# A change to a kernel

A Trainium2 kernel in Tile. Each change is traced through the code before it is run; then its result is given, and at the end why.

## The inputs

From the reference program:

~~~python
D_MODEL = 1024
BATCH = 1
SEQ = 512
DEPTH = 2
GRID_W = 64
CTX_LEN = 256
HEAD_DIM = 128
N_HEADS = D_MODEL // HEAD_DIM
N_KV_HEADS = N_HEADS // 4
Q_GROUP = N_HEADS // N_KV_HEADS
Q_BLOCK = 128
ATTN_SCALE = HEAD_DIM ** -0.5
ROPE_THETA = 10000.0
ROPE_PAIRS = HEAD_DIM // 4
CONV_WIDTH = 31
CONV_CH = D_MODEL
POOL_WINDOWS = (2, 4, 8, 16)
POOL_GROUPS = len(POOL_WINDOWS)
POOL_CH = D_MODEL
POOL_GROUP_CH = POOL_CH // POOL_GROUPS
N_BRANCH = 3
D_FF = 2816
FFN_CONV_WIDTH = 3
N_MOD = 6
ATTN_W = N_HEADS * HEAD_DIM
KV_W = N_KV_HEADS * HEAD_DIM
Q_END = ATTN_W
K_END = Q_END + KV_W
V_END = K_END + KV_W
CONV_END = V_END + 2 * CONV_CH
POOL_END = CONV_END + POOL_CH
D_IN = POOL_END + N_BRANCH * D_MODEL
DEEPNORM_ALPHA = (2 * DEPTH) ** 0.25
DEEPNORM_BETA = (8 * DEPTH) ** -0.25
LN_EPS = 1e-5
RMS_EPS = 1e-6
PLE_DIM = 256
EPS = 1e-6
MLA_HEADS = 4
MLA_Q_RANK = 384
MLA_KV_RANK = 256
MLA_NOPE = 128
MLA_ROPE = 64
MLA_V = 128
MLA_WIDTH = MLA_HEADS * MLA_V
GLA_HEADS = 4
def setup_inputs(seed=0):
    out = dict(first_inputs(seed))
    for name, value in second_inputs(seed + 1).items():
        if name != "x":
            out[name + "_2"] = value
    return out
def setup_inputs(seed=0):
    import zlib
    import numpy as np
    out = dict(_drawn_inputs(seed))
    spreads = {}
    factors = {'ctx': 8.0,
     'c_ctx': 5.424,
     'b_ada': 4.355,
     'b_in': 8.0,
     'q_gain': 8.0,
     'k_gain': 8.0,
     'conv_dw_b': 8.0,
     'conv_ln_g': 8.0,
     'conv_ln_b': 8.0,
     'conv_pw_b': 8.0,
     'pool_scale': 6.181,
     'b_out': 7.228,
     'ffn_dw_b': 8.0,
     'ln_mix_2': 2.744,
     'mla_q_norm_2': 8.0,
     'mla_kv_norm_2': 8.0,
     'gla_b_gate_fwd_2': 3.775,
     'gla_b_gate_bwd_2': 3.639,
     'gla_out_norm_2': 5.497,
     'ple_norm_2': 200.0,
     'final_norm_2': 21.588}
    for name, (base, spread) in spreads.items():
        noise = np.random.default_rng([zlib.crc32(name.encode()), seed]).standard_normal(out[name].shape)
        drawn = base * np.exp(spread * noise) if base else spread * noise
        out[name] = jnp.asarray(drawn.astype(out[name].dtype))
    for name, factor in factors.items():
        out[name] = (out[name] * factor).astype(out[name].dtype)
    return out
~~~

## The kernel

This version passes the check below. Parts that the changes do not touch are left out, as marked.

~~~python
import itertools
from contextlib import ExitStack
import numpy as np
import concourse.bass as bass
import concourse.tile as tile
from concourse import mybir
from concourse.masks import make_identity
F32 = mybir.dt.float32
F32R = mybir.dt.float32r
I32 = mybir.dt.int32
U32 = mybir.dt.uint32
AF = mybir.ActivationFunctionType
ALU = mybir.AluOpType
AX = mybir.AxisListType
PSUM = bass.MemoryType.PSUM
DRAM = bass.MemoryType.DRAM
P = 128
D = 1024
KT = 8
SEQ = 512
CTX = 256
NTOK = SEQ + CTX
# ... lines 23 to 40 left out
COLS2 = [("ln_mix", 8), ("q_norm", 3), ("kv_norm", 2), ("gate_b", 4), ("out_norm", 1), ("ple_norm", 8)]
# ... lines 42 to 52 left out
        t = self.pieces[k // self.kp][i]
        o = (k % self.kp) * self.mc
        return t[:, o + c0:o + c1]
    def hi(self, k, c0, c1):
        return self.part(0, k, c0, c1)
    def lo(self, k, c0, c1):
        return self.part(1, k, c0, c1)
# ... lines 60 to 66 stand in the diff
    nfirst = (1, 3)
    nrings = (dict(T=12, N="T", Q="T", W=5, U="W", E="X", P="A", KV="A", H="A"),
# ... lines 69 to 74 stand in the diff
        self.es, self.tc, self.nc, self.a = es, tc, tc.nc, a
        nc = self.nc
        self.n_w, self.npt, self.nps = 0, 0, 0
        self.cst = es.enter_context(tc.tile_pool(name="cst", bufs=1))
        self.wp = es.enter_context(tc.tile_pool(name="wp", bufs=1))
        self.xp = es.enter_context(tc.tile_pool(name="xp", bufs=1))
        self.dr = es.enter_context(tc.tile_pool(name="dr", bufs=1, space=DRAM))
        self.uid = 0
        self.cols2 = []
        for l in range(DEPTH):
            t = self.cst.tile([P, NCOL2], F32, name=f"cols2{l}")
            nc.sync.dma_start(t, a["cols2"][l])
            self.cols2.append(t)
# ... lines 88 to 92 left out
        self.ones = c.tile([P, P], F32, name="ones")
        nc.vector.memset(self.ones, 1.0)
        self.cmean = c.tile([P, P], F32, name="cmean")
        nc.vector.memset(self.cmean, 1.0 / 32)
    def nm(self, s):
        self.uid += 1
        return f"{s}{self.uid}"
    def al(self, role, dt=F32):
        pool, tag, bufs, w = self.roles[role]
        return pool.tile([P, w], dt, tag=tag, bufs=bufs, name=self.nm(tag))
    def A(self, dt=F32):
        return self.al("A", dt)
    def B(self, dt=F32):
        return self.al("B", dt)
    def T(self, dt=F32):
        return self.al("T", dt)[:, :SEQ]
    def U(self, dt=F32):
        return self.al("U", dt)
    def G(self, dt=F32):
        return self.al("G", dt)
    def X(self, dt=F32):
        return self.al("X", dt)
    def S(self, n=16, dt=F32, tag="small"):
        return self.cst.tile([P, 16], dt, tag=tag, bufs=24, name=self.nm("s"))[:, :n]
    def ps(self, tag="pp"):
# ... lines 118 to 120 left out
        return pool.tile([P, w], F32, tag=tag, bufs=bufs, name=self.nm(tag))
    def ps2(self, *tags):
        self.nps += 1
        return self.ps(tags[self.nps % len(tags)])
    def rings(self, l, p):
        width = dict(N=512, Q=512, T=512, W=(816, 512)[l], U=(816, 544)[l], E=NTOK, P=NTOK, KV=NTOK, H=(NTOK, 512)[l])
        for r, n in self.nrings[l].items():
            self.roles[r] = self.roles[n] if isinstance(n, str) else (p, r, n, width[r])
    def wload(self, src, kt, mc):
        nc = self.nc
        self.pump()
        kp = min(kt, 1024 // mc)
        pieces = []
        for k0 in range(0, kt, kp):
            n = min(kp, kt - k0) * mc
            raw = self.wp.tile([P, 1024], F32, tag="wr", bufs=self.NWR, name=self.nm("wr"))
            hi = self.wp.tile([P, 1024], F32R, tag="wh", bufs=self.NWH, name=self.nm("wh"))
            lo = self.wp.tile([P, 1024], F32R, tag="wl", bufs=self.NWH, name=self.nm("wl"))
            with self.tc.high_priority(offset=self.wprio):
                nc.sync.dma_start(raw[:, :n].rearrange("p (k m) -> p k m", m=mc), src[:, k0:k0 + n // mc, :])
                nc.scalar.copy(hi[:, :n], raw[:, :n])
                self.n_w += 1
                eng = nc.gpsimd if self.n_w % 8 < self.wshare else nc.vector
                eng.tensor_tensor(lo[:, :n], raw[:, :n], hi[:, :n].bitcast(F32), ALU.subtract)
            pieces.append((hi, lo))
        return W(pieces, kp, mc)
    def mm(self, out, l, r, start, stop):
        self.nc.tensor.matmul(out, l, r, start=start, stop=stop)
    def proj(self, ps, w, m0, m1, xs, segs, ks=None, start=True, stop=True):
        ks = list(range(len(xs))) if ks is None else ks
        for i, k in enumerate(ks):
            xh, xl = xs[k] if isinstance(xs, list) else xs[k]
            first, last = start and i == 0, stop and i == len(ks) - 1
            wh, wl = w.hi(i, m0, m1), w.lo(i, m0, m1)
            for c0, n in segs:
                self.mm(ps[:m1 - m0, c0:c0 + n], wh, xh[:, c0:c0 + n], first, False)
# ... lines 157 to 184 left out
        s1 = self.ps("st")
# ... lines 186 to 188 left out
        mb = self.ps("st")
# ... lines 190 to 194 left out
    def inv_rms(self, ys, n, d, eps, tmp, out=None):
        nc = self.nc
        s2 = self.ps("st")
# ... lines 198 to 208 left out
        pv = self.ps("st")
# ... lines 210 to 217 left out
    def ln_tile(self, r, n, tag="st"):
        rb = self.ps(tag)
# ... lines 220 to 226 left out
    def split(self, hi, lo, t):
        self.nc.scalar.copy(hi, t)
        self.nc.vector.tensor_tensor(lo, t, hi.bitcast(F32), ALU.subtract)
# ... lines 230 to 245 left out
    def ada_step(self, l, chunks, k, st, raw):
        nc = self.nc
        nj = len(chunks)
        if k == 0:
            if l not in self.mods:
                self.mods[l] = self.c1.tile([P, 48, 2], F32, name=f"mods{l}")
            st["acc"] = self.c1.tile([P, 512], F32, tag="adac", bufs=1, name=self.nm("adac"))
        ps, cp = self.ps("ada"), st["acc"]
# ... lines 254 to 266 left out
        for j, ch in enumerate(chunks):
            src = pt[:, :512].rearrange("p (q x) -> p q x", q=4)[:, :, 32 * j:32 * j + 2]
# ... lines 269 to 275 left out
    def affine_mod(self, l, ms, mt, g=None, b=None):
        v = self.nc.vector
        G = self.c1.tile([P, 8, 2], F32, tag="aff", bufs=8, name=self.nm("G"))
# ... lines 279 to 282 left out
        bb = b.unsqueeze(2).broadcast_to([P, 8, 2])
# ... lines 284 to 294 left out
        for src in ("rope_cos", "rope_sin"):
# ... lines 296 to 301 left out
    def norm_rope(self, ps, pvw, brow, nh, tp, tab, ss):
        nc = self.nc
        n = 2 * nh * P
        C, S, g = tab
# ... lines 306 to 312 left out
        if tp < 2:
# ... lines 314 to 316 left out
            sv = S.rearrange("p (t d) -> p t d", t=4)[:, 2 * tp:2 * tp + 2].unsqueeze(2).broadcast_to([P, 2, nh, P])
# ... lines 318 to 325 left out
    def tok_proj(self, ps, w, xs, c0, m0=0):
# ... lines 327 to 334 left out
    def kv(self, l, j, toks, out):
# ... lines 336 to 342 left out
        ss = self.S(6)
# ... lines 344 to 368 left out
    def qproj(self, l, hp, toks, tab, ntp, out):
# ... lines 370 to 373 left out
        ss = self.S(12)
# ... lines 375 to 402 left out
    def softmax(self, ps, n, sc, out):
        nc = self.nc
        nm = self.S(1, tag="sx")
# ... lines 406 to 408 left out
        sm = self.S(1, tag="sx")
# ... lines 410 to 412 left out
        nc.scalar.activation(out, out, AF.Copy, scale=rs)
    def head(self, l, h, ntp, out):
# ... lines 415 to 417 left out
        th = out["gate", h // 2][h % 2]
        hd = h % 2
        m = self.X()
        bv = self.col(l, "b_v")[:, h // 4:h // 4 + 1]
        for tp in range(ntp):
# ... lines 423 to 427 left out
                ps = self.ps("ps")
# ... lines 429 to 435 left out
            po = self.ps("pv")
            nkt = nk // P
            for kk in range(0, nkt, 2):
# ... lines 439 to 445 left out
                for i in range(2):
                    kt = kk + i + k0 // P
                    first, last = kk + i == 0, kk + i == nkt - 1
                    vs = slice(kt * P, (kt + 1) * P)
                    ss = slice(i * 256, (i + 1) * 256)
# ... lines 451 to 464 left out
    def gate_steps(self, l, i, pr, hs, segs, n, role, out):
        nc = self.nc
        w = self.wload(self.a["w_in"][l, CH_GATE + 4 * i + pr], KT, 256)
        for t in range(2):
            ps = self.ps("pp")
            self.proj(ps, w, t * P, (t + 1) * P, hs, segs)
            th = self.al(role)
# ... lines 472 to 475 left out
    def conv_in(self, l, t, hs, segs, yd):
# ... lines 477 to 479 left out
        pa = self.ps("pp")
# ... lines 481 to 489 left out
        th = self.al("E")
# ... lines 491 to 516 left out
    def pool_branch(self, l, g, hs, segs, out, md):
# ... lines 518 to 522 left out
        for i in range(2):
# ... lines 524 to 535 left out
            cur, wd = f, 2
            while wd < win:
# ... lines 538 to 542 left out
                cur, oth = oth, cur
# ... lines 544 to 557 left out
        yield from self.gate_steps(l, 2, g, hs, segs, n, "E", ths)
        w = self.wload(self.a["pool_w"][l, g], 2, 256)
        for i in range(2):
# ... lines 561 to 563 left out
            th = ths[i]
# ... lines 565 to 571 left out
    def mixer(self, l, xsrc, hs, toks, region):
# ... lines 573 to 583 left out
        md = [self.dr.tile([P, NTOK], F32, name=self.nm("md")) for _ in range(KT)]
# ... lines 585 to 597 left out
        streams = {
# ... lines 599 to 607 left out
        for step in self.steps[l].replace(" ", ""):
# ... lines 609 to 617 left out
        rb = self.ln_tile(self.ln(yv, n, self.B), n)
# ... lines 619 to 625 left out
        for t in range(KT):
# ... lines 627 to 629 left out
            th = self.B()
# ... lines 631 to 654 left out
    def out_ffn(self, l, xsrc, mh):
# ... lines 656 to 677 left out
        h2 = [(None, None)] * KT
        for s, (c0, sn) in enumerate(bsegs):
# ... lines 680 to 689 left out
            rb = self.ln_tile(self.ln(yv, sn, self.B), sn)
# ... lines 691 to 740 left out
    def ffn_up(self, l, f, h2, segs, n):
        w = self.wload(self.a["w_up"][l, f], KT, 256)
        pa, pu = self.ps("pp"), self.ps("pp")
# ... lines 744 to 746 left out
    def ffn_act(self, l, f, pa, pu, segs, n):
# ... lines 748 to 755 left out
        th = self.B()
# ... lines 757 to 762 left out
    def block1(self, es1):
        nc, tc, a = self.nc, self.tc, self.a
        self.c1 = es1.enter_context(tc.tile_pool(name="c1", bufs=1))
# ... lines 766 to 778 left out
        nc.scalar.activation(cth, cT, AF.Tanh, scale=0.5)
# ... lines 780 to 794 left out
        with ExitStack() as es:
# ... lines 796 to 816 left out
            for half in range(2):
# ... lines 818 to 824 left out
                G = self.c1.tile([P, 4, 2], F32, name=f"g0{half}")
                nc.vector.tensor_scalar(G, self.mods[0][:, 8 + f.start:8 + f.stop, :], 1.0, None, op0=ALU.add)
                Bt = self.mods[0][:, f, :]
                for t in range(f.start, f.stop):
# ... lines 829 to 832 left out
                    for s, (c0, sn) in enumerate(segs):
                        xv, gs, bs = x[:, c0:c0 + sn], G[:, t % 4, s:s + 1], Bt[:, t % 4, s:s + 1]
# ... lines 835 to 846 left out
        with ExitStack() as es:
            cp = es.enter_context(tc.tile_pool(name="cp", bufs=1, reuse_waits="tile"))
            C = (cp, "C", self.NC1, 512)
# ... lines 850 to 864 left out
            for s, (c0, sn, r) in enumerate(rs):
                with tc.high_priority(offset=self.bprio if s == 0 else 0):
                    rb = self.ln_tile(r, sn, "pt")
# ... lines 868 to 890 left out
            for c0, n, r in rs:
                with tc.high_priority(offset=self.bprio if c0 == 0 else 0):
                    rb = self.ln_tile(r, n)
                    for t in range(KT):
                        xv, b = xs[t][:, c0:c0 + n], self.col(1, "ln2_b")[:, t:t + 1]
# ... lines 896 to 921 left out
    def trig(self):
# ... lines 923 to 931 left out
        k = self.C()
        v.tensor_scalar(k, ang, float(np.float32(1 / (2 * np.pi))), 12582912.0, op0=ALU.mult, op1=ALU.add)
        v.tensor_scalar(k, k, 12582912.0, None, op0=ALU.subtract)
# ... lines 935 to 945 left out
        halves = [slice(0, 256), slice(256, 512)]
        for o, c in zip(self.sin, halves):
# ... lines 948 to 951 left out
        for o, c in zip(self.cos, halves):
            nc.scalar.activation(o, k[:, c], AF.Sin)
    def C(self, dt=F32):
        return self.al("C", dt)
    def M(self, dt=F32):
        return self.al("M", dt)
    def L(self, dt=F32):
        return self.al("L", dt)
    def col2(self, l, name):
        o, w = OFF2[name]
        return self.cols2[l][:, o:o + w]
    def bcast_tile(self, r, rb):
        pb = self.ps("pv")
        self.bcast_cols(pb, r, 4)
        self.nc.scalar.copy(rb, pb)
        return rb
    def norm_in(self, h, g, st, c0, n):
        nc = self.nc
        if "x" not in st:
            st["x"] = [(self.M(F32R), self.M(F32R)) for _ in range(KT)]
        if "r" not in st:
            st["r"] = self.S(4)
            st["rb"] = self.C()
        for t in range(KT):
# ... lines 976 to 978 left out
            nc.scalar.activation(a, hv, AF.Identity, scale=g[:, t:t + 1])
            nc.vector.scalar_tensor_tensor(b, hv, g[:, t:t + 1], a.bitcast(F32), ALU.mult, ALU.subtract)
        r = st["r"][:, c0 // P:(c0 + n) // P]
        self.inv_rms([h[t][:, c0:c0 + n] for t in range(KT)], n, D, RMS_EPS, self.C, r)
        pb = self.ps("st")
        self.bcast_cols(pb, r, n // P)
        nc.scalar.copy(st["rb"][:, c0:c0 + n], pb[:, :n])
    def halves(self, srcs, xs, evac, after=None):
        for c0 in (0, 256):
            for ci, src in enumerate(srcs):
                w = self.wload(src, KT, 256)
                for i in range(2):
                    ps = self.ps("pp")
                    self.proj(ps, w, i * P, (i + 1) * P, xs, [(c0, 256)])
                    evac(2 * ci + i, ps[:, c0:c0 + 256], slice(c0, c0 + 256))
            if after is not None:
                after(c0, 256)
    def block2(self, h):
        nc, tc, a = self.nc, self.tc, self.a
        with ExitStack() as es:
            ps = es.enter_context(tc.tile_pool(name="ps2", bufs=1, space=PSUM, reuse_waits="tile"))
            self.pstags = {"pp": (ps, 2, 512), "ps": (ps, 2, 512), "pt": (ps, 1, 512), "pv": (ps, 1, 512),
                           "ga": (ps, 1, 512), "gb": (ps, 1, 512)}
            self.pstags["st"] = "pt"
            cp = self.c2 = es.enter_context(tc.tile_pool(name="cp2", bufs=1, reuse_waits="tile"))
            self.roles = {"C": (cp, "C", self.NC2, 512), "G": (cp, "G", self.NG2, 1024), "M": (cp, "M", self.NCM, 512),
                          "L": (cp, "L", self.NCG, 512)}
            for t in "LMCG":
                nc.gpsimd.memset(self.al(t)[:, :1], 0.0)
            st = {}
            for c0 in (0, 256):
                with tc.high_priority(offset=self.bprio if c0 == 0 else 0):
# ... lines 1011 to 1019 stand in the diff
            self.trig()
            for l in range(DEPTH):
                nc.sync.dma_start(self.wgs[l][64:80, :], a["w_gate_f"][l])
                nc.sync.dma_start(self.wgs[l][96:112, :], a["w_gate_b"][l])
            for l in range(DEPTH):
                st = self.layer2(l, h, st)
    def final(self, h, c0, n):
        nc = self.nc
        hv = [h[t][:, c0:c0 + n] for t in range(KT)]
        r = self.inv_rms(hv, n, D, RMS_EPS, self.C)
        pb = self.ps("st")
        self.bcast_cols(pb, r, n // P)
        for t in range(KT):
            o = self.C()
            nc.vector.scalar_tensor_tensor(o[:, :n], hv[t], self.fin[:, t:t + 1], pb[:, :n], ALU.mult, ALU.mult)
            nc.sync.dma_start(self.a["out"][t][:, c0:c0 + n], o[:, :n])
    def lowrank_in(self, ps, g, ab, c, acc, r0, first, last):
        nc = self.nc
        a, b = ab[0][:, c], ab[1][:, c]
        nc.scalar.activation(a, ps, AF.Identity, scale=g)
        nc.vector.scalar_tensor_tensor(b, ps, g, a.bitcast(F32), ALU.mult, ALU.subtract)
        sq = self.M()[:, :c.stop - c.start]
        nc.scalar.activation(sq, ps, AF.Square)
        self.mm(acc[r0:r0 + 32, c], self.ones[:, :32], sq, first, last)
    def lowrank_scale(self, cp, r0, r1, r, d):
        nc = self.nc
        pv = self.ps("pv")
        for t in range(4):
            self.mm(pv[:, t:t + 1], cp[r0:r1, t * P:(t + 1) * P], self.cmean[r0:r1, 0:1], True, True)
        x = self.S(4)
        nc.vector.tensor_scalar(x, pv[:, :4], 1.0 / d, None, op0=ALU.mult)
        nc.vector.tensor_tensor(x, x, r, ALU.mult)
        nc.vector.tensor_tensor(x, x, r, ALU.mult)
        nc.vector.tensor_scalar(x, x, RMS_EPS, None, op0=ALU.add)
        y = self.rsqrt(x, 4)
# ... lines 1055 to 1075 stand in the diff
        S4 = [(0, SEQ)]
        hn, r, rb = st["x"], st["r"], st["rb"]
        W2 = a["w_in2"]
        def pj(w, i):
# ... lines 1080 to 1096 stand in the diff
                ps = self.ps("pp")
                self.tok_proj(ps, w, hn, c0)
# ... lines 1099 to 1117 stand in the diff
        qsc = self.S(4)
# ... lines 1119 to 1137 stand in the diff
        self.wshare = self.wshare_rest
        st2 = {}
        def evac(t, ps, c):
            nc.vector.scalar_tensor_tensor(h[t][:, c], ps, 0.5, h[t][:, c], ALU.mult, ALU.add)
        self.halves([a["w_out2"][l, pr] for pr in range(4)], ms[4:] + ms[:4], evac,
                    lambda c0, n: self.norm_in(h, self.col2(l, "ple_norm"), st2, c0, n))
        st3 = {"x": st2["x"]}
        def evac2(t, ps, c):
            z = self.C()
            nc.vector.tensor_tensor(z[:, :256], ps, st2["rb"][:, c], ALU.mult)
            nc.scalar.activation(z[:, :256], z[:, :256], AF.Tanh, scale=0.5)
            nc.vector.scalar_tensor_tensor(z[:, :256], z[:, :256], 1.0, pts[t][:, c], ALU.add, ALU.mult)
            nc.gpsimd.tensor_tensor(h[t][:, c], h[t][:, c], z[:, :256], ALU.add)
        if l + 1 < DEPTH:
            after = lambda c0, n: self.norm_in(h, self.col2(l + 1, "ln_mix"), st3, c0, n)
        else:
# ... lines 1154 to 1160 stand in the diff
        e = self.G()
        mns = []
        for d in range(2):
            ps = self.ps2("ga", "ps")
            p0 = 64 + 32 * d
# ... lines 1166 to 1185 stand in the diff
            ri, li = ((31, 63), (32, 0))[d]
# ... lines 1187 to 1193 stand in the diff
            g.memset(qb[64:128, :SEQ], 0.0)
            v.tensor_tensor(qb[0:64, :SEQ], q[0:64, :], E[0:64, :], ALU.mult)
# ... lines 1196 to 1303 stand in the diff
        for hh in range(2):
            for t in range(4):
                o = og[:, t * 256 + hh * P:t * 256 + (hh + 1) * P]
                if t % 2:
                    s.activation(o, o, AF.Copy, scale=r[:, 2 * t + hh:2 * t + hh + 1])
                else:
                    v.tensor_scalar(o, o, r[:, 2 * t + hh:2 * t + hh + 1], None, op0=ALU.mult)
            pt = self.ps2("gb", "pt")
            for t in range(4):
                nc.tensor.transpose(pt[:, t * P:(t + 1) * P], og[:, t * 256 + hh * P:t * 256 + (hh + 1) * P], self.ident)
            o = self.L()
            v.tensor_scalar(o, pt, self.col2(l, "out_norm"), None, op0=ALU.mult)
# ... lines 1316 to 1321 stand in the diff
        qr, qk = {}, {}
        wk = {}
        def proj_head(h):
            if h % 2 == 0:
# ... lines 1326 to 1332 stand in the diff
            ps = self.ps("pp")
            self.proj(ps, wk["k"], m.start, m.stop, ckv, S4)
            kn = self.M()
            nc.vector.tensor_tensor(kn, ps, rkb, ALU.mult)
            kh, kl = self.M(F32R), self.M(F32R)
            self.split(kh, kl, kn)
            ps = self.ps("pp")
            self.proj(ps, wk["q"], m.start, m.stop, cq, S4)
            qh, ql = self.M(F32R), self.M(F32R)
            self.split(qh, ql, ps)
            qk[h] = (kh, kl, qh, ql)
        proj_head(0)
        w = self.wload(a["w_ukv"][l, 1], 2, 512)
        vs = []
        for t in range(4):
            ps = self.ps("pp")
            for k in range(2):
                xh, xl = ckv[k]
                c = slice(t * P, (t + 1) * P)
                self.mm(ps, xh[:, c], w.hi(k, 0, 512), k == 0, False)
                self.mm(ps, xh[:, c], w.lo(k, 0, 512), False, False)
                self.mm(ps, xl[:, c], w.hi(k, 0, 512), False, k == 1)
            v = self.G(F32R)
            vh, vl = v[:, :SEQ], v[:, SEQ:]
            nc.scalar.activation(vh, ps, AF.Copy, scale=rkv[:, t:t + 1])
            nc.vector.scalar_tensor_tensor(vl, ps, rkv[:, t:t + 1], vh.bitcast(F32), ALU.mult, ALU.subtract)
            vs.append((vh, vl))
        for h in range(4):
# ... lines 1361 to 1364 left out
            if h == 2:
                for hd in range(4, 8):
                    t, sg = self.C(), self.C()
                    nc.sync.dma_start(t, md[hd])
                    nc.sync.dma_start(sg, sgd[hd])
                    nc.gpsimd.tensor_tensor(t, t, sg, ALU.mult)
                    x, y = self.L(F32R), self.L(F32R)
                    self.split(x, y, t)
                    ms[hd] = (x, y)
            kh, kl, qh, ql = qk.pop(h)
            rh, rl = qr[h // 2]
            rr = slice(64 * (h % 2), 64 * (h % 2) + 64)
            sg = self.L()
            nc.sync.dma_start(sg, sgd[h])
            for tp in range(2):
                pr = []
                for j in range(2):
                    t = 2 * tp + j
                    c = slice(t * P, (t + 1) * P)
                    ps = self.ps("ps")
                    self.mm(ps, qh[:, c], kh, True, False)
                    self.mm(ps, qh[:, c], kl, False, False)
                    self.mm(ps, ql[:, c], kh, False, False)
                    self.mm(ps, rh[rr, c], krh[rr], False, False)
                    self.mm(ps, rh[rr, c], krl[rr], False, False)
                    self.mm(ps, rl[rr, c], krh[rr], False, True)
                    p = self.M()
                    self.softmax(ps, SEQ, qsc[:, t:t + 1], p)
                    pr.append(p)
                po = self.ps("pv")
                for kk in range(0, 4, 2):
                    self.npt += 1
                    pt = self.ps(("pt", "ga", "gb")[self.npt % 3])
                    for i in range(2):
                        for j in range(2):
                            nc.tensor.transpose(pt[:, i * 256 + j * P:i * 256 + (j + 1) * P],
                                                pr[j][:, (kk + i) * P:(kk + i + 1) * P], self.ident)
                    ph, pl = self.M(F32R), self.M(F32R)
                    self.split(ph, pl, pt)
                    for i in range(2):
                        kt = kk + i
                        vc = slice(h * P, (h + 1) * P)
                        ss = slice(i * 256, (i + 1) * 256)
                        self.mm(po[:, :256], vs[kt][0][:, vc], ph[:, ss], kt == 0, False)
                        self.mm(po[:, :256], vs[kt][0][:, vc], pl[:, ss], False, False)
                        self.mm(po[:, :256], vs[kt][1][:, vc], ph[:, ss], False, kt == 3)
                sc = sg[:, tp * 256:(tp + 1) * 256]
                nc.vector.tensor_tensor(sc, po[:, :256], sc, ALU.mult)
            al = self.C if h < 3 else self.L
            x, y = al(F32R), al(F32R)
            self.split(x, y, sg)
            ms[h] = (x, y)
        return pts
def col(v):
    return np.ascontiguousarray(v.reshape(-1, P).T)
def pack(w, order, mc):
    k = w.shape[0]
    w = w[:, order].reshape(k // P, P, len(order) // mc, mc)
    return np.ascontiguousarray(w.transpose(2, 1, 0, 3))
def r_(a, b):
    return list(range(a, b))
def prepare(inp):
    f = {k: np.asarray(v) for k, v in inp.items()}
    out = {}
    out["xT"] = np.ascontiguousarray(np.concatenate([f["x"][0], f["ctx"][0]], 0).T.reshape(KT, P, NTOK))
    out["cT"] = np.ascontiguousarray(np.stack([f["c"][0], f["c_ctx"]], -1).reshape(KT, P, 2).transpose(1, 0, 2))
# ... lines 1431 to 1439 left out
    out["conv_pw"] = np.stack([pack(f["conv_pw_w"][l], r_(0, D), 256) for l in range(DEPTH)])
    out["w_out"] = np.stack([pack(f["w_out"][l], r_(0, D), 256) for l in range(DEPTH)])
# ... lines 1442 to 1445 left out
    out["w_down"] = np.stack([pack(f["w_down"][l], r_(0, D), 256) for l in range(DEPTH)])
    out["pool_w"] = np.ascontiguousarray(f["pool_w"].reshape(DEPTH, 4, 2, P, 256).transpose(0, 1, 3, 2, 4))
    cols = []
    for l in range(DEPTH):
# ... lines 1450 to 1455 left out
        parts = [col(d[nm]) for nm, _ in COLS1[:-2]]
        parts.append(f["conv_dw_w"][l].reshape(31, 8, P).transpose(2, 1, 0).reshape(P, 248))
        parts.append(f["ffn_dw_w"][l].reshape(3, FT, P).transpose(2, 1, 0).reshape(P, 66))
        cols.append(np.concatenate(parts, 1))
    out["cols1"] = np.ascontiguousarray(np.stack(cols))
    out["gains"] = np.ascontiguousarray(np.concatenate([f["q_gain"], f["k_gain"]], 1))
    out["b_rows"] = np.ascontiguousarray(f["b_in"][:, :1280])
# ... lines 1463 to 1476 left out
    out["w_out2"] = np.stack([pack(np.roll(f["w_out_2"][l], 512, axis=0), r_(0, D), 256) for l in range(DEPTH)])
    out["w_ple_gate"] = np.stack([pack(f["w_ple_gate_2"][l], r_(0, D), 256) for l in range(DEPTH)])
    out["w_ple_proj"] = np.stack([pack(f["w_ple_proj_2"][l], r_(0, D), 512) for l in range(DEPTH)])
    out["pT"] = np.ascontiguousarray(f["p_2"][:, 0].transpose(0, 2, 1).reshape(DEPTH, 2, P, SEQ))
    out["positions"] = f["positions_2"]
    out["w_gate_f"], out["w_gate_b"] = f["gla_w_gate_fwd_2"], f["gla_w_gate_bwd_2"]
    out["final_norm"] = col(f["final_norm_2"])
    cols = []
    for l in range(DEPTH):
        d = {"ln_mix": f["ln_mix_2"][l], "q_norm": f["mla_q_norm_2"][l], "kv_norm": f["mla_kv_norm_2"][l],
             "gate_b": np.concatenate([f["gla_b_gate_fwd_2"][l], f["gla_b_gate_bwd_2"][l]]),
             "out_norm": f["gla_out_norm_2"][l], "ple_norm": f["ple_norm_2"][l]}
        cols.append(np.concatenate([col(d[nm]) for nm, _ in COLS2], 1))
# ... lines 1490 to 1496 stand in the diff
    tok = np.arange(SEQ)
    ang = np.stack([(tok // 64), (tok % 64)], -1).astype(np.float32)[..., None] * inv
    cs, sn = np.cos(ang), np.sin(ang)
    cos = np.stack([cs, cs], 2).reshape(4, P, P).transpose(1, 0, 2).reshape(P, 512)
    sin = np.stack([sn, -sn], 2).reshape(4, P, P).transpose(1, 0, 2).reshape(P, 512)
    out["rope_cos"], out["rope_sin"] = np.ascontiguousarray(cos), np.ascontiguousarray(sin)
    edge = np.ones((4, 16), np.float32)
    for g, w in enumerate(WINDOWS):
# ... lines 1505 to 1512 left out
def kernel(**inputs):
# ... lines 1514 to 1526 left out
    return np.ascontiguousarray(r.results[0]["out"].reshape(D, SEQ).T)[None]
~~~

## The check

Each version is built for the chip and then run in the instruction-level simulator with its race detector on. The run must end, and the outputs must be finite and agree with the reference within bounds. A version can fail by a data race, a semaphore race, a deadlock, NaN or inf, wrong values, a read of memory that it has not written, or a refusal by the build. The simulator fills memory that was never written with NaN and refuses most reads of bytes that still belong to an earlier tile. Tile gives a tile its slot at its first write; tiles of one tag take their slots in the order in which the code first writes them, while other ready work may be reordered; a deadlock over slots is found when the kernel is built.

## Change 1, to the kernel above

~~~diff
--- before.py
+++ after.py
@@ -60,7 +60,7 @@
 class Net:
     NA, NB, NT, NU, NW = 25, 13, 12, 0, 5
     NC1, NT1, NW1, NU1, NP1, NB1 = 27, 11, 4, 5, 3, 30
-    NC2, NCG, NCM, NG2 = 20, 12, 24, 4
+    NC2, NCG, NCM, NG2 = 20, 13, 24, 7
     NWR, NWH = 3, 4
     wprio, cprio = 300, -1500
     wshare_attn, wshare_rest, wshare = 0, 0, 0
@@ -69,6 +69,7 @@
               dict(T=11, N="T", Q="T", W=4, U=5, E="X", P=3, KV=4, H="A"))
     steps = ("cckkkkggqqqthhhccqqiqiccippppppgtghhhcicqqqiicckkkkpppptppgghhccqqhqcciiippppppggthhchciiipppppp",
              "kkkkqqccggthhccqqiiccppppppggthhccqqiikkkkccppppppggthhccqqiiccppppppggthhcciipppppp")
+    steps2 = "00" + "g0g1g" + "g0010" + "g1g0g1g0" + "c1c1c1c1" + "r1"
     bprio, sprio = 300, 500
     wshare_mla = 0
     def __init__(self, es, tc, a):
@@ -1011,9 +1012,11 @@
                     self.norm_in(h, self.col2(0, "ln_mix"), st, c0, 256)
             spare = [x[:, SEQ:NTOK] for x in h]
             self.mask = spare[0].bitcast(U32)
+            self.maskb = spare[7].bitcast(U32)[:, :P]
             self.wgs = spare[1:3]
             self.cos, self.sin = spare[3:5], spare[5:7]
             nc.sync.dma_start(self.mask, a["mask"])
+            nc.sync.dma_start(self.maskb, a["maskb"])
             self.scan_m = cp.tile([P, SEQ], F32, name="scan_m")
             nc.gpsimd.memset(self.scan_m, 1.0)
             nc.gpsimd.memset(self.scan_m.rearrange("p (c i) -> p c i", i=64)[:, :, 0:1], 0.0)
@@ -1055,21 +1058,27 @@
         z = self.S(4)
         nc.vector.tensor_tensor(z, y, r, ALU.mult)
         return z
-    def rope2(self, src, r0, r1, al):
-        nc = self.nc
-        x, sw = al(), al()
-        n = r1 - r0
-        for b in range(0, P, n):
-            nc.scalar.copy(x[b:b + n, :], src[r0:r1, :])
+    def rope2(self, src, n, al, tmp):
+        nc = self.nc
+        if n == P:
+            x = tmp()
+            nc.scalar.copy(x, src)
+            rot, own = x, src
+        else:
+            rot, own = src, tmp()
+            for b in range(0, P, n):
+                nc.sync.dma_start(own[b:b + n, :], src[0:n, :])
+        sw = tmp()
         for b in range(0, P, 32):
-            o = r0 + (b ^ 32) % n
-            nc.vector.tensor_copy(sw[b:b + 32, :], src[o:o + 32, :])
+            o = (b ^ 32) % n
+            nc.sync.dma_start(sw[b:b + 32, :], rot[o:o + 32, :])
+        y = tmp()
         for i, c in enumerate((slice(0, 256), slice(256, 512))):
-            nc.gpsimd.tensor_tensor(x[:, c], x[:, c], self.cos[i], ALU.mult)
+            nc.vector.tensor_tensor(y[:, c], own[:, c], self.cos[i], ALU.mult)
             nc.vector.tensor_tensor(sw[:, c], sw[:, c], self.sin[i], ALU.mult)
-        nc.vector.tensor_tensor(x, x, sw, ALU.add)
+        nc.vector.tensor_tensor(y, y, sw, ALU.add)
         a, b = al(F32R), al(F32R)
-        self.split(a, b, x)
+        self.split(a, b, y)
         return a, b
     def layer2(self, l, h, st):
         nc, tc, a = self.nc, self.tc, self.a
@@ -1080,17 +1089,21 @@
             ps = self.ps("pp")
             self.proj(ps, w, i * P, (i + 1) * P, hn, S4)
             return ps
+        sm = self.C()
         qk = [self.C() for _ in range(4)]
-        sm = self.C()
         cq, ckv = [(self.C(F32R), self.C(F32R))], []
         gv = [self.C() for _ in range(4)]
         acc = self.ps("pv")
+        md = [None] * 8
+        gla = [self.gla(l, j, qk[j], qk[2 + j], sm, gv, md, (self.C, self.L)[j]) for j in range(2)]
         def evac0(t, ps, c):
-            if t < 5:
-                o = qk[t] if t < 4 else sm
-                nc.vector.scalar_tensor_tensor(o[:, c], ps, 0.125 if t < 2 else 1.0, rb[:, c], ALU.mult, ALU.mult)
+            if t == 1:
+                self.lowrank_in(ps, self.col2(l, "q_norm")[:, 0:1], cq[0], c, acc, 0, True, True)
             else:
-                self.lowrank_in(ps, self.col2(l, "q_norm")[:, 0:1], cq[0], c, acc, 0, True, True)
+                o = qk[t - 2] if t else sm
+                nc.vector.scalar_tensor_tensor(o[:, c], ps, 0.125 if t in (2, 3) else 1.0, rb[:, c], ALU.mult, ALU.mult)
+                if t == 0 and c.start:
+                    next(gla[0])
         def values(c0, n):
             for ci in range(2):
                 w = self.wload(W2[l, 5 + ci], KT, 256)
@@ -1099,19 +1112,40 @@
                 for j in range(2):
                     t = c0 // P + j
                     nc.scalar.activation(gv[t][:, ci * 256:(ci + 1) * 256], ps[:, j * 256:(j + 1) * 256], AF.Copy, scale=r[:, t:t + 1])
-        self.halves([W2[l, 0], W2[l, 1], W2[l, 2]], hn, evac0, values)
-        gq, gk = qk[:2], qk[2:]
-        md = [None] * 8
-        self.gla(l, 0, gq[0], gk[0], sm, gv, md)
-        w = self.wload(W2[l, 3], KT, 256)
-        for i in range(2):
-            cq.append((self.C(F32R), self.C(F32R)))
-            self.lowrank_in(pj(w, i), self.col2(l, "q_norm")[:, i + 1:i + 2], cq[-1], slice(0, SEQ), acc, 32 * i + 32, True, True)
-        w = self.wload(W2[l, 4], KT, 256)
-        for i in range(2):
-            ckv.append((self.C(F32R), self.C(F32R)))
-            self.lowrank_in(pj(w, i), self.col2(l, "kv_norm")[:, i:i + 1], ckv[-1], slice(0, SEQ), acc, 96, i == 0, i == 1)
-        krh, krl = self.rope2(sm, 0, 64, self.M)
+        self.halves([W2[l, 2], W2[l, 0], W2[l, 1]], hn, evac0, values)
+        sgd = []
+        def out_gates():
+            for ci in range(4):
+                w = self.wload(W2[l, 7 + ci], KT, 256)
+                for i in range(2):
+                    ps = pj(w, i)
+                    t, th = self.C(), self.C()
+                    nc.vector.tensor_tensor(t, ps, rb, ALU.mult)
+                    nc.scalar.activation(th, t, AF.Tanh, scale=0.5)
+                    nc.vector.scalar_tensor_tensor(t, th, 1.0, t, ALU.add, ALU.mult)
+                    d = self.dr.tile([P, SEQ], F32, name=self.nm("sgd"))
+                    nc.sync.dma_start(d, t)
+                    sgd.append(d)
+                    yield
+        def lowrank():
+            w = self.wload(W2[l, 3], KT, 256)
+            for i in range(2):
+                cq.append((self.C(F32R), self.C(F32R)))
+                self.lowrank_in(pj(w, i), self.col2(l, "q_norm")[:, i + 1:i + 2], cq[-1], slice(0, SEQ), acc, 32 * i + 32, True, True)
+                yield
+            w = self.wload(W2[l, 4], KT, 256)
+            for i in range(2):
+                ckv.append((self.C(F32R), self.C(F32R)))
+                self.lowrank_in(pj(w, i), self.col2(l, "kv_norm")[:, i:i + 1], ckv[-1], slice(0, SEQ), acc, 96, i == 0, i == 1)
+                yield
+        kr = []
+        def key_rope():
+            kr.append(self.rope2(sm, 64, self.M, self.C))
+            yield
+        streams = {"0": gla[0], "1": gla[1], "g": out_gates(), "c": lowrank(), "r": key_rope()}
+        for step in self.steps2:
+            next(streams[step])
+        krh, krl = kr[0]
         cp = self.M()
         nc.scalar.copy(cp, acc)
         rq = self.lowrank_scale(cp, 0, 96, r, 384)
@@ -1119,19 +1153,6 @@
         nc.vector.tensor_scalar(qsc, rq, 192.0 ** -0.5, None, op0=ALU.mult)
         rkv = self.lowrank_scale(cp, 96, 128, r, 256)
         rkb = self.bcast_tile(rkv, self.c2.tile([P, SEQ], F32, tag="rkb", bufs=1, name=self.nm("rkb")))
-        self.gla(l, 1, gq[1], gk[1], sm, gv, md)
-        sgd = []
-        for ci in range(4):
-            w = self.wload(W2[l, 7 + ci], KT, 256)
-            for i in range(2):
-                ps = pj(w, i)
-                t, th = self.C(), self.C()
-                nc.vector.tensor_tensor(t, ps, rb, ALU.mult)
-                nc.scalar.activation(th, t, AF.Tanh, scale=0.5)
-                nc.vector.scalar_tensor_tensor(t, th, 1.0, t, ALU.add, ALU.mult)
-                d = self.dr.tile([P, SEQ], F32, name=self.nm("sgd"))
-                nc.sync.dma_start(d, t)
-                sgd.append(d)
         ms = [None] * KT
         self.wshare = self.wshare_mla
         pts = self.mla(l, cq, ckv, krh, krl, qsc, rkv, rkb, sgd, md, ms)
@@ -1154,7 +1175,7 @@
             after = lambda c0, n: self.final(h, c0, n)
         self.halves([a["w_ple_gate"][l, pr] for pr in range(4)], st2["x"], evac2, after)
         return st3
-    def gla(self, l, j, q, k, sm, gv, md):
+    def gla(self, l, j, q, k, sm, gv, md, al):
         nc = self.nc
         v, s, g = nc.vector, nc.scalar, nc.gpsimd
         wg = self.wgs[l]
@@ -1166,20 +1187,22 @@
             self.mm(ps, wg[p0:p0 + 16, j * P:(j + 1) * P], sm[p0:p0 + 16, :], True, True)
             b = self.col2(l, "gate_b")[:, 2 * d + j:2 * d + j + 1]
             s.activation(e[:, d * SEQ:(d + 1) * SEQ], ps, AF.Abs, bias=b)
-            mn = self.L()
+            mn = self.M()
             v.tensor_scalar(mn, ps, b, 0.0, op0=ALU.add, op1=ALU.min)
             mns.append(mn)
         s.activation(e, e, AF.Exp, scale=-1.0)
         s.activation(e, e, AF.Ln, bias=1.0)
+        yield
         c8 = "p (c i) -> p c i"
+        tc4 = "p (t c i) -> p t c i"
         kin, kst, qint, kss, qss, bd, D = [], [], [], [], [], [], []
         qx = self.G()
         g.memset(qx[0:64, SEQ:], 0.0)
         g.memset(qx[64:128, :SEQ], 0.0)
         for d in range(2):
             la = mns[d]
-            g.tensor_tensor(la, la, e[:, d * SEQ:(d + 1) * SEQ], ALU.subtract)
-            b = self.L()
+            v.tensor_tensor(la, la, e[:, d * SEQ:(d + 1) * SEQ], ALU.subtract)
+            b = self.M()
             bs, ls = (b, la) if d == 0 else (b[:, ::-1], la[:, ::-1])
             v.tensor_tensor_scan(bs, self.scan_m, ls, 0.0, ALU.mult, ALU.add)
             bv = b.rearrange(c8, i=64)
@@ -1187,7 +1210,7 @@
             d1 = la
             dv = d1.rearrange(c8, i=64)
             v.tensor_tensor(dv, bv, bv[:, :, ri:ri + 1].broadcast_to([P, 8, 64]), ALU.subtract)
-            E = self.L()
+            E = self.M()
             s.activation(E, d1, AF.Exp, scale=1 / 16)
             qb = self.G()
             g.memset(qb[0:64, SEQ:], 0.0)
@@ -1196,108 +1219,99 @@
             v.tensor_tensor(qb[64:128, SEQ:], q[64:128, :], E[64:128, :], ALU.mult)
             bd.append(qb)
             s.activation(E, d1, AF.Exp, scale=-1 / 16)
-            kt = self.L()
+            kt = al()
             g.tensor_tensor(kt, k, E, ALU.mult)
             kin.append(kt)
             dec = self.S(8)
             s.activation(dec.unsqueeze(2), bv[:, :, li:li + 1], AF.Exp, scale=1 / 16)
             v.tensor_tensor(dv, bv[:, :, li:li + 1].broadcast_to([P, 8, 64]), bv, ALU.subtract)
             s.activation(d1, d1, AF.Exp, scale=1 / 16)
-            ks = self.L()
+            ks = al()
             g.tensor_tensor(ks, k, d1, ALU.mult)
             kst.append(ks)
             s.activation(b, b, AF.Exp, scale=1 / 16)
-            qi = self.L()
+            qi = al()
             v.tensor_tensor(qi, q, b, ALU.mult)
-            qv = qi.rearrange("p (t c i) -> p t c i", c=2, i=64)[:, :, 1 - d, :]
+            qv = qi.rearrange(tc4, c=2, i=64)[:, :, 1 - d, :]
             xv = qx.rearrange("p (h t c i) -> p h t c i", h=2, c=2, i=64)[:, :, :, 1 - d, :]
             s.copy(xv[0:64, 0], qv[0:64])
             s.copy(xv[64:128, 1], qv[64:128])
-            fk, fq = self.S(8), self.S(8)
             dv2 = dec.rearrange("p (t c) -> p t c", c=2)
-            fk2 = fk.rearrange("p (t c) -> p t c", c=2)
-            fq2 = fq.rearrange("p (t c) -> p t c", c=2)
-            v.memset(fk, 1.0)
-            v.memset(fq, 1.0)
-            v.tensor_copy(fk2[:, :, d:d + 1], dv2[:, :, 1 - d:2 - d])
-            v.tensor_copy(fq2[:, :, 1 - d:2 - d], dv2[:, :, d:d + 1])
             Dt = self.S(4)
             v.tensor_tensor(Dt.unsqueeze(2), dv2[:, :, 0:1], dv2[:, :, 1:2], ALU.mult)
             D.append(Dt)
-            kk = self.L()
-            g.tensor_tensor(kk.rearrange(c8, i=64), ks.rearrange(c8, i=64), fk.unsqueeze(2).broadcast_to([P, 8, 64]), ALU.mult)
+            kk = self.M()
+            kv, sv = kk.rearrange(tc4, c=2, i=64), ks.rearrange(tc4, c=2, i=64)
+            s.copy(kv[:, :, 1 - d, :], sv[:, :, 1 - d, :])
+            g.tensor_tensor(kv[:, :, d, :], sv[:, :, d, :], dv2[:, :, 1 - d:2 - d].broadcast_to([P, 4, 64]), ALU.mult)
             kss.append(kk)
-            g.tensor_tensor(qi.rearrange(c8, i=64), qi.rearrange(c8, i=64), fq.unsqueeze(2).broadcast_to([P, 8, 64]), ALU.mult)
+            g.tensor_tensor(qv, qv, dv2[:, :, d:d + 1].broadcast_to([P, 4, 64]), ALU.mult)
             qss.append(qi)
+            yield
         st = [{}, {}]
         for d in range(2):
             order = (0, 1, 2) if d == 0 else (3, 2, 1)
             pt = self.ps2("gb", "pt")
             for i, t in enumerate(order):
                 nc.tensor.transpose(pt[:, i * P:(i + 1) * P], kss[d][:, t * P:(t + 1) * P], self.ident)
-            kT = self.L()
+            kT = self.M()
             s.copy(kT[:, :384], pt[:, :384])
             prev = None
+            pu = self.ps2("ga", "ps")
+            sp = self.L()
             for i, t in enumerate(order):
-                if i % 2 == 0:
-                    pu = self.ps2("ga", "ps")
-                    sp = self.L()
-                    g.memset(sp, 0.0)
-                o = (i % 2) * 256
-                self.mm(pu[:, o:o + 256], kT[:, i * P:(i + 1) * P], gv[t][:, 2 * j * P:2 * j * P + 256], True, True)
-                cur = sp[:, o:o + 256]
+                cc = slice(i * P, (i + 1) * P)
                 for hh in range(2):
-                    rr, cc = slice(64 * hh, 64 * hh + 64), slice(P * hh, P * hh + P)
-                    if prev is None:
-                        v.tensor_copy(cur[rr, cc], pu[rr, o + P * hh:o + P * hh + P])
-                    else:
-                        v.scalar_tensor_tensor(cur[rr, cc], prev[rr, cc], D[d][rr, t:t + 1], pu[rr, o + P * hh:o + P * hh + P],
-                                               ALU.mult, ALU.add)
+                    rr = slice(64 * hh, 64 * hh + 64)
+                    self.mm(pu[rr, cc], kT[:, i * P + 64 * hh:i * P + 64 * hh + 64],
+                            gv[t][:, (2 * j + hh) * P:(2 * j + hh + 1) * P], True, True)
+                cur = sp[:, cc]
+                if prev is None:
+                    v.tensor_copy(cur, pu[:, cc])
+                else:
+                    v.scalar_tensor_tensor(cur, prev, D[d][:, t:t + 1], pu[:, cc], ALU.mult, ALU.add)
                 prev = cur
                 st[d][t + 1 if d == 0 else t - 1] = cur
         og = self.G()
         ss = self.S(8)
-        junk = self.L()
-        mF = self.mask[:, 0:P].rearrange("p (h i) -> p h i", h=2)
-        mB = self.mask[:, P:2 * P].rearrange("p (h i) -> p h i", h=2)
+        yield
+        h2 = "p (h i) -> p h i"
         for t in range(4):
             pa = self.ps2("ga", "ps")
-            for d in range(2):
-                bv = bd[d].rearrange("p (h x) -> p h x", h=2)
-                for c in range(2):
-                    x0 = (2 * t + c) * 64
-                    self.mm(pa[64 * c:64 * c + 64, d * P:(d + 1) * P].rearrange("p (h i) -> p h i", h=2),
-                            kin[d][:, x0:x0 + 64], bv[:, :, x0:x0 + 64], True, True)
+            pf = pa[:, 0:256].rearrange(h2, h=2)
+            pb = pa[:, 256:384].rearrange(h2, h=2)
             xv = qx.rearrange("p (h x) -> p h x", h=2)
-            for d in range(2):
-                kc, qc = (2 * t + d) * 64, (2 * t + 1 - d) * 64
-                self.mm(pa[64 * d:64 * d + 64, 256:384].rearrange("p (h i) -> p h i", h=2),
-                        kst[d][:, kc:kc + 64], xv[:, :, qc:qc + 64], True, True)
+            for c in range(2):
+                x0, rr = (2 * t + c) * 64, slice(64 * c, 64 * c + 64)
+                bf, bb = (bd[d].rearrange("p (h x) -> p h x", h=2)[:, :, x0:x0 + 64] for d in range(2))
+                self.mm(pf[rr, :, rr], kin[0][:, x0:x0 + 64], bf, True, True)
+                self.mm(pb[rr], kin[1][:, x0:x0 + 64], bb, True, True)
+                qc = (2 * t + 1 - c) * 64
+                self.mm(pf[rr, :, 64 * (1 - c):64 * (1 - c) + 64], kst[c][:, x0:x0 + 64], xv[:, :, qc:qc + 64], True, True)
             at = self.L()
             g.memset(at, 0.0)
-            av = at[:, :256].rearrange("p (h i) -> p h i", h=2)
-            tb = at[:, 256:384].rearrange("p (h i) -> p h i", h=2)
-            pf = pa[:, 0:P].rearrange("p (h i) -> p h i", h=2)
-            pb = pa[:, P:2 * P].rearrange("p (h i) -> p h i", h=2)
-            px = pa[:, 256:384].rearrange("p (h i) -> p h i", h=2)
-            v.copy_predicated(tb, mB, pb)
+            av = at[:, :256].rearrange(h2, h=2)
+            tb = at[:, 256:384].rearrange(h2, h=2)
+            v.copy_predicated(av, self.mask.rearrange(h2, h=2), pf)
+            v.copy_predicated(tb, self.maskb.rearrange(h2, h=2), pb)
             for c in range(2):
-                rr, ii = slice(64 * c, 64 * c + 64), slice(64 * c, 64 * c + 64)
-                oo = slice(64 * (1 - c), 64 * (1 - c) + 64)
-                v.copy_predicated(av[rr, :, ii], mF[rr], pf[rr])
-                v.tensor_tensor(av[rr, :, ii], av[rr, :, ii], tb[rr], ALU.add)
-                s.copy(av[rr, :, oo], px[rr])
+                rr = slice(64 * c, 64 * c + 64)
+                v.tensor_tensor(av[rr, :, rr], av[rr, :, rr], tb[rr], ALU.add)
             po = self.ps2("gb", "pt")
-            ds = [d for d in range(2) if t in st[d]]
-            for i, d in enumerate(ds):
-                nc.tensor.matmul(po[:, :256], qss[d][:, t * P:(t + 1) * P], st[d][t], start=i == 0, stop=False,
+            for hh in range(2):
+                rr, cc = slice(64 * hh, 64 * hh + 64), slice(hh * P, (hh + 1) * P)
+                first = True
+                for d in range(2):
+                    if t in st[d]:
+                        nc.tensor.matmul(po[:, cc], qss[d][rr, t * P:(t + 1) * P], st[d][t][rr], start=first, stop=False,
+                                         skip_group_check=True)
+                        first = False
+                nc.tensor.matmul(po[:, cc], at[:, cc], gv[t][:, (2 * j + hh) * P:(2 * j + hh + 1) * P], start=False, stop=True,
                                  skip_group_check=True)
-            for hh in range(2):
-                nc.tensor.matmul(po[:, hh * P:(hh + 1) * P], at[:, hh * P:(hh + 1) * P],
-                                 gv[t][:, (2 * j + hh) * P:(2 * j + hh + 1) * P], start=False, stop=hh == 1, skip_group_check=True)
             s.copy(og[:, t * 256:(t + 1) * 256], po[:, :256])
             for hh in range(2):
-                s.activation(junk[:, :P], po[:, hh * P:(hh + 1) * P], AF.Square, accum_out=ss[:, 2 * t + hh:2 * t + hh + 1])
+                s.activation(at[:, 384:512], po[:, hh * P:(hh + 1) * P], AF.Square, accum_out=ss[:, 2 * t + hh:2 * t + hh + 1])
+            yield
         x = self.S(8)
         v.tensor_scalar(x, ss, 1.0 / P, RMS_EPS, op0=ALU.mult, op1=ALU.add)
         r = self.rsqrt(x, 8)
@@ -1316,6 +1330,7 @@
             dd = self.dr.tile([P, SEQ], F32, name=self.nm("gmd"))
             nc.sync.dma_start(dd, o)
             md[4 + 2 * j + hh] = dd
+        yield
     def mla(self, l, cq, ckv, krh, krl, qsc, rkv, rkb, sgd, md, ms):
         nc, a = self.nc, self.a
         S4 = [(0, SEQ)]
@@ -1326,7 +1341,7 @@
                 w = self.wload(a["w_uq"][l, 2], 3, 256)
                 ps = self.ps("pp")
                 self.proj(ps, w, (h // 2) * P, (h // 2 + 1) * P, cq, S4)
-                qr[h // 2] = self.rope2(ps, 0, P, self.M)
+                qr[h // 2] = self.rope2(ps, P, self.M, self.M)
                 wk["q"] = self.wload(a["w_uq"][l, h // 2], 3, 256)
                 wk["k"] = self.wload(a["w_ukv"][l, 0][:, :, 256 * (h // 2):256 * (h // 2) + 256], 2, 256)
             m = slice((h % 2) * P, (h % 2 + 1) * P)
@@ -1490,7 +1505,10 @@
     out["cols2"] = np.ascontiguousarray(np.stack(cols))
     i64 = np.arange(64)
     mf = (i64[:, None] <= i64[None, :]).astype(np.uint32)
-    out["mask"] = np.ascontiguousarray(np.tile(np.concatenate([mf, mf, mf.T, mf.T], 1), (2, 1)))
+    one = np.ones((64, 64), np.uint32)
+    half = np.block([[mf, one], [one, mf]])
+    out["mask"] = np.ascontiguousarray(np.concatenate([half, half], 1))
+    out["maskb"] = np.ascontiguousarray(np.tile(np.concatenate([mf.T, mf.T], 1), (2, 1)))
     p = np.arange(P)
     out["inv"] = np.stack([(10000.0 ** (-(p % 32) / 32)).astype(np.float32), np.where((p // 32) % 2 == 0, -1, 1).astype(np.float32)], -1)
     inv = (10000.0 ** (-np.arange(32) / 32)).astype(np.float32)
~~~

### Trace

1. The hunks, in order.
- Ring sizes: L goes from 12 to 13 slots of 512 columns, G from 4 to 7 slots of 1024.
- `steps2` is a new schedule string.
- `maskb` sits in `spare[7]`, with its own DMA.
- `rope2` swaps partitions by SBUF-to-SBUF DMA and takes a `tmp` allocator.
- `layer2`: the chunk order becomes 2, 0, 1, `evac0` is re-indexed, and gla, gates, lowrank and key rope become interleaved generators.
- `gla`: temporaries move from L to M, and `kt`, `ks`, `qi` come from `al`. State and output matmuls get new partition ranges, score matmuls new columns (tags ga, ps, gb, pt).
- `mla` calls the new `rope2`; `prepare` builds new masks.

2. SBUF growth. Three G slots add 3 × 4096 = 12288 bytes and one L slot adds 2048, 14336 bytes per partition. The other live pools are partly in lines left out, so the total cannot be formed.

3. Yield counts. `gla` yields once after Ln, twice in the d loop, once after the states, four times in the t loop and once at the end: 9. `steps2` holds "0" 2+1+3+2 = 8 times, plus the `next(gla[0])` in `evac0`: 9. It holds "1" 1+1+2+4+1 = 9 times, "g" 3+1+4 = 8 times (4 × 2 yields), "c" 4 and "r" 1. Every generator reaches its last yield exactly.

4. `evac0`. Chunk `W2[l, 2]` formerly gave t = 4 (`sm`) and t = 5 (`cq[0]`); it now gives t = 0 and 1. t = 2..5 go to `qk[0..3]`, scaled 0.125 for 2 and 3. `next(gla[0])` fires at t = 0, c.start = 256, after both halves of `sm` are written. That first segment reads only `sm`, `wg` and the bias.

5. M ring, 24 slots. `hn` holds 16 until the last "c" step. On top: gla0 first takes mns × 2; d = 0 takes b, E, kk; d = 1 takes b, E, kk. At the d = 1 `kk`, live tiles are at most mns1, b1, E1, kk0 and kk1. In "g0g1g" gla0 adds kT (kk0, kk1, kT), then gla1 takes mns × 2. The peak stays near 6 of the 8 free slots, and each release depends only on earlier code.

6. G ring, 7 slots. gla0 takes e, qx, qb0, qb1, og. gla1's e comes sixth. In "g0010" gla1 takes qx (seventh) and qb0, which needs the slot of gla0's e, last read at the d = 1 `la` subtract. In "g1g0g1g0" gla1's qb1 needs another slot. Live then are qx0, both qb of gla0, og0, e1, qx1 and gla1's qb0: 7. e1 is last read by `v.tensor_tensor(la, la, e[...], ALU.subtract)`, which needs no new G slot, so the memset on qb1 can follow it. og1 is first written at gla1's t = 0, after gla0's t = 3 has freed qx0 and its qb tiles. No cycle.

7. C ring, 20 slots. sm, qk × 4, cq[0] × 2 and gv × 4 make 11. gla0 adds kt, ks, qi twice: 17, after which qk[0] and qk[2] free: 15. A gate step takes t and th briefly: 17. qk[1] and qk[3] free after gla1's d = 1. gla0's six free after its t = 3. The c steps then add 8 to sm, cq[0] and gv: 15. Key rope adds own, sw, y: 18. Within 20.

8. L ring, 13 slots. gla0 holds sp × 2 and `at`; gla1 adds six, then sp × 2: 11, plus `o` at the end of gla0. This fits.

9. State matmuls. `pu[rr, cc]` has lhsT `kT[:, 64 columns]` over all 128 partitions, so these are column tiles at 0 and 64. Each is a single start-and-stop matmul. `cur` reads all 128 partitions of `cc`, both halves written. Columns 384..511 of `sp` are never read.

10. Score matmuls. For c = 0, `pf[0:64, :, 0:64]` gets the forward diagonal block, `pb[0:64]` the backward one, and `pf[0:64, :, 64:128]` gets kst[0] of chunk 2t against xv of chunk 2t+1. This matches the old d = 0 cross term with kc = 2t·64 and qc = (2t+1)·64; c = 1 mirrors it. All 384 columns are written on all partitions. `half = [[mf, one], [one, mf]]` masks the diagonal blocks and passes the cross blocks; `maskb` is mf.T tiled to [128, 128]. The add `av[rr, :, rr] + tb[rr]` has both inputs starting at the same partition.

11. `kk` and `qv`. The old fk scaled chunk d by `dv2[1-d]` and left chunk 1-d alone; the copy plus multiply does that and covers both chunks. The old fq scaled chunk 1-d by `dv2[d]`; `qv` is that chunk, copied into `xv` before scaling.

12. `rope2`. For n = 128, `sw` takes blocks 32, 0, 96, 64 of x, and `own` is the PSUM source, one PSUM input per VectorE op. For n = 64, `own` doubles `sm[0:64]` and `sw` takes 32, 0, 32, 0. Both DMA sides are SBUF, which DMA can reach.

13. Output matmuls, values. For hh = 0, t = 1: d = 0 with start, d = 1 adds, then `at` adds into columns 0..127. The hh = 1 start clears the bank's bits only after that group is issued, and keeps its data. For t = 0 only d = 1 exists, for t = 3 only d = 0; `first` covers both.

14. Output matmuls, row tiles. `qss[d][rr, ...]` and `st[d][t][rr]` have 64 partitions, starting at 0 for hh = 0 and at 64 for hh = 1: two row tiles of one tiling mode. Both write `po`, one PSUM tile and one bank, on all four quadrants (columns 0..127 and 128..255). The Trainium skill, page "PSUM — Partial Sum Buffer", states that different row tiles may not access one bank at once, that software must synchronise them, and that disjoint columns do not help. Tile gives two TensorE instructions queue order only. Does the full-array `at[:, cc]` matmul between them close it? It needs all rows, but no semaphore sits between the row-0 matmul and the row-64 matmul. The Trainium skill, page "TensorE: Matmul & The Clock Gate", gives in-order start and end, while tiles run concurrently; it does not say that a full matmul separates them. The old code used full-height qss and a zero-padded state here, so this pairing is new. The score matmuls in `mla` use a single `rr` per tile.

15. Weighing. Rings, indices and values close. The SBUF growth of 14336 bytes is unsummed and would be met first if it overflowed. The fault present on every trip is step 14: row-0 and row-64 matmuls into one bank of `po` without a wait, first at gla0's t = 0. The intervening full matmul leaves some doubt. The forecast is a PSUM bank conflict.

Verdict before the run: it fails with a data race (chance of passing: 40 in 100).

### Result

The version failed with a data race.

~~~text
PsumBankConflict: PSUM bank conflict (core 0): PE WRITE(gb3726_23181) and the earlier PE WRITE(gb3726_23181) both use PSUM bank 7, partitions 0-31, and nothing orders them: the earlier instruction is PE instruction #14219 and engine PE is only synchronized with PE instructions through #14211. PSUM collision: two Tensor Engine matmuls from different row tiles (stationary operands at SBUF partitions 0 and 64, tiling mode 64x128) write the same PSUM bank quadrant (partitions 0-127 and 0-127) without ordering. The PE array runs different row tiles of one tiling mode concurrently; on trn2 this is NRT error 1004 (PSUM_COLLISION) at 4 or more fp32 columns per matmul and silently wrong sums at 1-2 columns.
Prior Instruction I-23183 :  PE Matmult out=[dt.float32@gb3726_23181_set:[[512, 128], [1, 128]]] in=[dt.float32@L3695_23014_set+128:[[512, 64], [1, 128]], dt.float32@C3675_22936_set+128:[[512, 64], [1, 128]]] start_tensor_calc=False stop_tensor_calc=False tile_size=(64, 128) tile_position=(0, 0) 
Current Instruction I-23185 :  PE Matmult out=[dt.float32@gb3726_23181_set+128:[[512, 128], [1, 128]]] in=[dt.float32@L3691_22997_set+32768:[[512, 64], [1, 128]], dt.float32@C3666_22905_set+32896:[[512, 64], [1, 128]]] start_tensor_calc=True stop_tensor_calc=False tile_size=(64, 128) tile_position=(64, 0) 
~~~

## Trying a fix

Step 14 found it: `st[d][t][rr]` at partitions 0 and 64, mode 64x128, both write gb3726, bank 7. Offset 128 on C3675 and C3666 makes the reported pair t = 1, not step 14's t = 0. A repair gives each `hh` its own PSUM tile.

~~~diff
--- before.py
+++ after.py
@@ -1298,18 +1298,17 @@
                 rr = slice(64 * c, 64 * c + 64)
                 v.tensor_tensor(av[rr, :, rr], av[rr, :, rr], tb[rr], ALU.add)
-            po = self.ps2("gb", "pt")
             for hh in range(2):
                 rr, cc = slice(64 * hh, 64 * hh + 64), slice(hh * P, (hh + 1) * P)
+                po = self.ps2("gb", "pt")
                 first = True
                 for d in range(2):
                     if t in st[d]:
-                        nc.tensor.matmul(po[:, cc], qss[d][rr, t * P:(t + 1) * P], st[d][t][rr], start=first, stop=False,
+                        nc.tensor.matmul(po[:, :P], qss[d][rr, t * P:(t + 1) * P], st[d][t][rr], start=first, stop=False,
                                          skip_group_check=True)
                         first = False
-                nc.tensor.matmul(po[:, cc], at[:, cc], gv[t][:, (2 * j + hh) * P:(2 * j + hh + 1) * P], start=False, stop=True,
+                nc.tensor.matmul(po[:, :P], at[:, cc], gv[t][:, (2 * j + hh) * P:(2 * j + hh + 1) * P], start=False, stop=True,
                                  skip_group_check=True)
-            s.copy(og[:, t * 256:(t + 1) * 256], po[:, :256])
-            for hh in range(2):
-                s.activation(at[:, 384:512], po[:, hh * P:(hh + 1) * P], AF.Square, accum_out=ss[:, 2 * t + hh:2 * t + hh + 1])
+                s.copy(og[:, t * 256 + hh * P:t * 256 + (hh + 1) * P], po[:, :P])
+                s.activation(at[:, 384:512], po[:, :P], AF.Square, accum_out=ss[:, 2 * t + hh:2 * t + hh + 1])
             yield
         x = self.S(8)
~~~

Consecutive `ps2` calls alternate "gb" and "pt", so the two row tiles write different banks, and a reused bank waits for the ScalarE reads of its previous tile. No bank is added. `ps2` now advances by three per t, so `pa` alternates "ga" and "ps"; each tile is still released by code written before its successor, so no cycle arises. The risk left is a fault that the race hid, in `rope2` or the masks. Chance of passing: 84 in 100.

The patched version passed the check.

The pass confirms that one PSUM tile per `hh` removes the conflict with the 64-row matmuls and 128-column states kept; the patched version was not run on a chip. It cures the fault: the two row tiles no longer share a bank within one t. Given up are the shared `po` bank and the single copy into `og`, now two per t. Step 14 names no t: the t = 0 that the paragraph before the patch ascribes to it stands in step 15.

## Why change 1 failed

The deciding rule is in the message and in the Trainium skill, page "PSUM — Partial Sum Buffer": different row tiles of one tiling mode may not write one bank × quadrant at once, and software must synchronise them.

Before the change, full-height `qss[d][:, ...]` against a zero-padded state left no row tiles writing `po`.

On a chip, overlap at 128 columns gives error 1004; whether the full-array matmul in between prevents it was not run.

The trace in hindsight. Step 14 decided it, with the right pair and rule. Its doubt over the intervening `at[:, cc]` matmul is settled for the checker: it does not count as ordering.

Step 15, "first at gla0's t = 0": the pair that the run reported is at t = 1.

Step 8, "then sp × 2: 11": gla0's two `sp`, its `at`, gla1's six and gla1's two `sp` are not live together, because gla0's t = 3 precedes gla1's state step; the live count there is 8.

Step 6, "gla1's e comes sixth": a slot is given at the first write, and `og` is first written at gla0's t = 0, after gla1's first segment, so gla1's `e` is fifth and gla0's `og` sixth; the rest of that count stands.

Step 7 left out `rb`, which `norm_in` takes with `st["rb"] = self.C()` and the gate steps read to their end: its 11, 17, 15 and 17 are 12, 18, 16 and 18, still within 20. Its closing 15 and 18 count all four `gv` tiles, but gla1's t steps free these one by one between the c steps, all before the key rope: the live counts there are 12 and 14.

Step 2 rested on left-out lines; the run reached the simulator, so the 14336 bytes fit and the build found no slot deadlock.

To carry over. When a change slices matmul operands so that they start at different partitions, such as 0 and 64, check whether those row tiles write the same PSUM bank and quadrant with no wait between them. Disjoint columns, queue order and a full-height matmul in between did not satisfy the check.
